# A change to a kernel

A Trainium2 kernel in raw Bass. Each change is traced through the code before it is run; then its result is given, and at the end why.

## The inputs

From the reference program:

~~~python
D_MODEL = 1024
BATCH = 1
SEQ = 1024
DEPTH = 1
DEC_BATCH = 1
DEC_SEQ = 256
PAST_LEN = 128
GRID_W = 64
CHUNK = 128
A_GROUPS = 4
A_WIDTH = 512
A_GC = A_WIDTH // A_GROUPS
POOL_WINDOWS = (2, 4, 8, 16)
B_WIDTH = 512
B_GC = B_WIDTH // len(POOL_WINDOWS)
N_HEADS = 8
N_KV_HEADS = 2
HEAD_DIM = 64
C_WIDTH = N_HEADS * HEAD_DIM
KV_WIDTH = N_KV_HEADS * HEAD_DIM
Q_BLOCK = 128
ROPE_THETA = 10000.0
ROPE_PAIRS_AXIS = HEAD_DIM // 4
D_WIDTH = 512
CONV_W = 3
N_BRANCHES = 4
A_COLS = 2 * A_WIDTH
B_COLS = B_WIDTH
C_COLS = C_WIDTH + 2 * KV_WIDTH
D_COLS = 3 * D_WIDTH
G_COLS = N_BRANCHES * D_MODEL
OFF_A = 0
OFF_B = OFF_A + A_COLS
OFF_C = OFF_B + B_COLS
OFF_D = OFF_C + C_COLS
OFF_G = OFF_D + D_COLS
N_IN = OFF_G + G_COLS
N_EXPERTS = 16
D_FF_EXPERT = 1024
EC_CAPACITY = 2
ALPHA = (2 * DEPTH) ** 0.25
BETA = (8 * DEPTH) ** -0.25
LN_EPS = 1e-5
RMS_EPS = 1e-6
kernel_name = 'hybrid_bidir_encoder_two_groups'
_drawn_inputs = setup_inputs
def setup_inputs(seed: int = 0) -> dict:
    key = jax.random.key(seed)
    ks = iter(jax.random.split(key, 40))
    def nrm(shape, scale):
        return jax.random.normal(next(ks), shape, jnp.float32) * scale
    L, D, E, F = DEPTH, D_MODEL, N_EXPERTS, D_FF_EXPERT
    return {
        'x_prompt': nrm((BATCH, SEQ, D), 1.0),
        'x_sample': nrm((DEC_BATCH, DEC_SEQ, D), 1.0),
        'c_prompt': nrm((BATCH, D), 1.0),
        'c_sample': nrm((DEC_BATCH, D), 1.0),
        'w_ada': nrm((L, D, 6 * D), 0.5 * D ** -0.5),
        'b_ada': nrm((L, 6 * D), 0.02),
        'w_in': nrm((L, D, N_IN), D ** -0.5),
        'a_ln_g': 1.0 + nrm((L, A_WIDTH), 0.02),
        'a_ln_b': nrm((L, A_WIDTH), 0.02),
        'a_ws': nrm((L, A_GROUPS, CHUNK, CHUNK), CHUNK ** -0.5),
        'a_bs': 1.0 + nrm((L, A_GROUPS, CHUNK), 0.02),
        'b_wg': nrm((L, len(POOL_WINDOWS), B_GC, B_GC), B_GC ** -0.5),
        'b_scale': 1.0 + nrm((L, B_WIDTH), 0.02),
        'c_q_g': 1.0 + nrm((L, HEAD_DIM), 0.02),
        'c_k_g': 1.0 + nrm((L, HEAD_DIM), 0.02),
        'd_conv': nrm((L, CONV_W, D_WIDTH), CONV_W ** -0.5),
        'p_a': nrm((L, A_WIDTH, D), A_WIDTH ** -0.5),
        'p_b': nrm((L, B_WIDTH, D), B_WIDTH ** -0.5),
        'p_c': nrm((L, C_WIDTH, D), C_WIDTH ** -0.5),
        'p_d': nrm((L, D_WIDTH, D), D_WIDTH ** -0.5),
        'w_o': nrm((L, D, D), BETA * D ** -0.5),
        'ln1_g': 1.0 + nrm((L, D), 0.02),
        'ln1_b': nrm((L, D), 0.02),
        'r_w': nrm((L, D, E), D ** -0.5),
        'r_b': nrm((L, E), 0.01),
        'e_w1': nrm((L, E, D, F), D ** -0.5),
        'e_w3': nrm((L, E, D, F), D ** -0.5),
        'e_w2': nrm((L, E, F, D), BETA * F ** -0.5),
        'ln2_g': 1.0 + nrm((L, D), 0.02),
        'ln2_b': nrm((L, D), 0.02),
    }
def setup_inputs(seed=0):
    import zlib
    import numpy as np
    out = dict(_drawn_inputs(seed))
    spreads = {}
    factors = {'b_ada': 4.297,
     'a_ln_g': 64.0,
     'a_ln_b': 64.0,
     'a_bs': 60.763,
     'b_scale': 50.0,
     'c_q_g': 48.327,
     'c_k_g': 48.604,
     'ln1_g': 7.636,
     'ln1_b': 7.703,
     'r_b': 64.0,
     'ln2_g': 7.608,
     'ln2_b': 8.024,
     'r_w': 4.212,
     'e_w1': 4.263,
     'e_w3': 3.973,
     'e_w2': 3.961}
    for name, (base, spread) in spreads.items():
        noise = np.random.default_rng([zlib.crc32(name.encode()), seed]).standard_normal(out[name].shape)
        drawn = base * np.exp(spread * noise) if base else spread * noise
        out[name] = __import__('jax').numpy.asarray(drawn.astype(out[name].dtype))
    for name, factor in factors.items():
        out[name] = (out[name] * factor).astype(out[name].dtype)
    return out
~~~

## The kernel

This version passes the check below. Parts that the changes do not touch are left out, as marked.

~~~python
import itertools
from contextlib import ExitStack
import numpy as np
import concourse.bass as bass
from concourse import mybir
F32 = mybir.dt.float32
U32 = mybir.dt.uint32
ALU = mybir.AluOpType
ACT = mybir.ActivationFunctionType
AX = mybir.AxisListType
ds = bass.ds
P = 128
T_PROMPT, T_SAMPLE = 1024, 256
# ... lines 14 to 17 left out
D = 1024
KD = D // P
W_BR = 512
KB = W_BR // P
# ... lines 22 to 29 left out
NE = 16
CAP_P, CAP_S = 2 * T_PROMPT // NE, 2 * T_SAMPLE // NE
CAP = CAP_P + CAP_S
# ... lines 33 to 40 left out
class Chain:
    def __init__(self, eng, sem):
        self.eng, self.sem, self.n, self.base = eng, sem, 0, 0
    def did(self, instruction):
        instruction.then_inc(self.sem, 1)
        self.n += 1
    def settle(self):
        self.eng.wait_ge(self.sem, self.base + self.n)
    def enter(self, i, per_turn):
        self.before, self.per = self.n, per_turn
        self.base, self.n = self.before + i * per_turn, 0
# ... lines 52 to 54 left out
def build(nc, x, c, w_ada, b_ada, w_in, a_ln_g, a_ln_b, a_ws, a_bs, b_wg, b_scale, c_q_g, c_k_g,
          d_conv, p_all, w_o, ln1_g, ln1_b, r_w, r_b, e_w1, e_w3, e_w2, ln2_g, ln2_b,
          rope, inv_count, out):
    with ExitStack() as ctx:
        def sb(name, shape, dt=F32):
            return ctx.enter_context(nc.sbuf_tensor(name, shape, dt))
        def sem(name):
            return ctx.enter_context(nc.semaphore(name))
        def sems(names):
            return [sem(name) for name in names.split()]
# ... lines 65 to 85 left out
        RQ = sb("RQ", [P, 8960])
        RV = sb("RV", [P, 5120])
        RY = sb("RY", [P, 5120])
        RW = sb("RW", [P, 3072])
        RT = sb("RT", [P, 7040])
        RC = sb("RC", [P, 2048])
# ... lines 92 to 120 left out
        PS = ctx.enter_context(nc.psum_tensor("PS", [P, 8, 512], F32))
# ... lines 122 to 138 left out
        HT, KH = T // 2, KD // 2
# ... lines 140 to 148 left out
        s2, s3, s4 = (RT[:, 4288 + 512 * i:4800 + 512 * i].rearrange("p (k n) -> p k n", k=KH) for i in range(3))
# ... lines 150 to 168 left out
        sums, inverse = small[:, 32:36], small[:, 36:40]
# ... lines 170 to 193 left out
        PT, ST = T_PROMPT // P, T_SAMPLE // P
# ... lines 195 to 200 left out
        affT = RT[0:TK, 0:HALF]
# ... lines 202 to 204 left out
        lpart_ps, lpart_sb = PS[:, 6, 128:256], RT[:, 5120:5248]
# ... lines 206 to 208 left out
        top_v, top_f = RT[0:TK, 512:640], RT[0:TK, 640:768]
        top_i = sb("top_i", [TK, CAP_P], U32)
        top_ranks = RT[:, 768:960].rearrange("p (a n) -> p a n", a=2)
        first_wins, index_gap = RT[:, 960:960 + NE], RT[:, 976:976 + NE]
        idx_p, idx_s = sb("idx_p", [P, NE], U32), sb("idx_s", [CAP_S, NE], U32)
        gate_p, gate_s = sb("gate_p", [P, NE]), sb("gate_s", [P, NE])
        get_idx_p, get_idx_s = sb("get_idx_p", [P, 1], U32), sb("get_idx_s", [CAP_S, 1], U32)
        add_idx_p, add_idx_s = sb("add_idx_p", [P, 1], U32), sb("add_idx_s", [P, 1], U32)
        QW = D // 4
# ... lines 218 to 220 left out
        w_half = [RV[:, 0:4096].rearrange("p (k n) -> p k n", k=KD)]
        w_half += [R1[:, 4096 * c:4096 * c + 4096].rearrange("p (k n) -> p k n", k=KD) for c in (4, 3, 2, 1, 0)]
        xg_p, xg_s = RQ[:, 0:D], RQ[0:CAP_S, D:2 * D]
        xgT, gT = (RQ[:, 2048 + 1280 * i:3328 + 1280 * i].rearrange("p (k n) -> p k n", k=KD) for i in range(2))
        g2_p, g2_s = RQ[:, 4608:4608 + D], RQ[:, 5632:5632 + QW]
        out_p, out_s = RQ[:, 5888:6912], RQ[:, 6912:6912 + QW]
        silu = [RQ[:, 7168 + CAP * s:7168 + CAP * (s + 1)] for s in range(2)]
        xt_p = PS[:, 0:2, :].rearrange("p a (b n) -> p (a b) n", n=P)
        xt_s = PS[:, 2, 0:KD * CAP_S].rearrange("p (k n) -> p k n", k=KD)
# ... lines 230 to 235 stand in the diff
        ln2g_b, ln2b_b = row(RY, 0), row(RY, 1)
        y_in = [row(RT, 1 + i) for i in range(5)] + [row(RW, i) for i in range(3)] + [row(RC, i) for i in range(ST)]
        chosen_in, y_spent = row(RY, 2), [row(RY, 3), row(RY, 4)]
        Y_LOADS = ((0,), (1,), (2, 3), (4, 5), (6, 7), (8, 9))
        nth_last = lambda i: i if i < PT else i + 1
        mod2_by_feature, mod2_rows_turned = sems("mod2_by_feature mod2_rows_turned")
        mod2_rows_copied, mod2_rows_stored = sems("mod2_rows_copied mod2_rows_stored")
        row_constants_in, w_o_in, x1_scaled = sems("row_constants_in w_o_in x1_scaled")
        sample_rows_in, router_w_in = sems("sample_rows_in router_w_in")
        y_row_stored, h2_row_stored = [sem("y_row_stored0"), sem("y_row_stored1")], [sem("h2_row_stored0"), sem("h2_row_stored1")]
        merged_tile_taken, w_o_product_done, y_gated, x_added = sems("merged_tile_taken w_o_product_done y_gated x_added")
        var2_ready, rstd2_ready, x1_ready, h2_ready = sems("var2_ready rstd2_ready x1_ready h2_ready")
        h2_turned, h2T_copied, logits_done, logit_max_ready = sems("h2_turned h2T_copied logits_done logit_max_ready")
        route_exp_done, affinity_ready, affinity_turned = sems("route_exp_done affinity_ready affinity_turned")
        affinity_copied = sem("affinity_copied")
        top_found, top_turned, top_copied, ramp_and_half2_reversed = sems("top_found top_turned top_copied ramp_and_half2_reversed")
        choice_ready, sample_choice_ready, sample_y_kept = sems("choice_ready sample_choice_ready sample_y_kept")
        sample_ab_done, sample_silu_done, sample_g_ready = sems("sample_ab_done sample_silu_done sample_g_ready")
        sample_g_turned, sample_gT_ready = sems("sample_g_turned sample_gT_ready")
        affT_filled, router_zeroed, logit_parts_done = sems("affT_filled router_zeroed logit_parts_done")
# ... lines 256 to 269 stand in the diff
        pair_weights_in, p_tiles_in = [sem("pair_weights_in0"), sem("pair_weights_in1")], sem("p_tiles_in")
        weight_sums_ready, token_sums_ready = sems("weight_sums_ready token_sums_ready")
        p_sums_ready, y_sums_ready = sems("p_sums_ready y_sums_ready")
        block_done, block_used, gate_ready, merge_added, conv_taken, conv_done = sems("block_done block_used gate_ready merge_added conv_taken conv_done")
        spatial_done, spatial_used, ya_ready = sems("spatial_done spatial_used ya_ready")
        pooled_by_pool, pooled_by_dve = sems("pooled_by_pool pooled_by_dve")
        branch_constants_in = sem("branch_constants_in")
        scores_done, score_max_ready, exp_done = sems("scores_done score_max_ready exp_done")
        inverse_ready, scaled_by_pool, scaled_by_act, prob_turned = sems("inverse_ready scaled_by_pool scaled_by_act prob_turned")
        probT_by_act, probT_by_dve, weighted_done, y_c_ready = sems("probT_by_act probT_by_dve weighted_done y_c_ready")
# ... lines 280 to 283 left out
        def gate_pairs(branch):
            return [Pair("gate", (COL_G + branch * D + 256 * i, COL_G + branch * D + 256 * i + P), 2 * i, branch, i) for i in range(4)]
# ... lines 286 to 301 left out
        def next_block(banks):
            bank = min(range(banks), key=lambda i: last_in_bank[i])
# ... lines 304 to 308 left out
        P_USE = ("p11", "p21", "p22", "p12")
# ... lines 310 to 341 left out
        setup_rows_in, silu_c_done, setup_rows_turned = sems("setup_rows_in silu_c_done setup_rows_turned")
        columns_ready = sem("columns_ready")
        w_ada_in = [sem(f"w_ada_in{m}") for m in range(4)]
        mod_ready_to_multiply, mod_parts_done = sems("mod_ready_to_multiply mod_parts_done")
        mod_parts_copied = sem("mod_parts_copied")
        mod_summed, mod_ready = sems("mod_summed mod_ready")
# ... lines 348 to 350 left out
        ws_in_sem, ws_turned = sems("ws_in_sem ws_turned")
        x_tile_in = [sem("x_tile_in0"), sem("x_tile_in1")]
        var_ready, rstd_ready, xh_ready, xh_turned = sems("var_ready rstd_ready xh_ready xh_turned")
        h_tile_ready, h_joined = sems("h_tile_ready h_joined")
        z1_done, z2_done, z3_done, z_copied, v_gelu_ready = sems("z1_done z2_done z3_done z_copied v_gelu_ready")
        qk_rotated, v_normed, v_ready, qk_turned, qk_copied = sems("qk_rotated v_normed v_ready qk_turned qk_copied")
        vector_own, pool_own = sems("vector_own pool_own")
        block = ctx.enter_context(nc.Block())
# ... lines 359 to 388 left out
        def _(sp):
# ... lines 390 to 460 left out
            sp.dma_start(wo_first, w_o[0:D - P, :].rearrange("(k p) n -> p k n", p=P)).then_inc(w_o_in, 16)
            sp.dma_start(wo_last, w_o[D - P:D, :]).then_inc(w_o_in, 16)
# ... lines 463 to 472 left out
            everywhere(sh2_b[1], mod_rows[1, D:2 * D]).then_inc(sample_rows_in, 16)
            everywhere(sc2_b[1], mod_rows[1, 2 * D:3 * D]).then_inc(sample_rows_in, 16)
# ... lines 475 to 481 left out
            def rows_turn(i, more, between=None):
                for s in range(2):
                    t = 2 * i + s
                    at = sp.snap(256 * i + P * s) if not isinstance(i, int) else 256 * i + P * s
                    if more:
                        sp.wait_ge(x_added, t + 1)
                        sp.dma_start(x_row[s], x[ds(at + 256, P), :]).then_inc(x_tile_in[s], 16)
                    sp.wait_ge(x1_scaled, t + 1)
                    sp.dma_start(y_rows[ds(at, P), :], xa_row[s]).then_inc(y_row_stored[s], 16)
# ... lines 491 to 494 left out
                    sp.dma_start(h2_rows[ds(at, P), :], h2_row[s]).then_inc(h2_row_stored[s], 16)
            HALVES = ((e_w1, 0), (e_w3, 0), (e_w1, 512), (e_w3, 512), (e_w2, 0), (e_w2, 512))
            def load_half(e, c):
                w, lo = HALVES[c]
                sp.dma_start(w_half[c], w[ds(e, 1), :, lo:lo + 512].rearrange("a (k p) n -> p (a k) n", p=P)) \
                  .then_inc(expert_half_in[c], 16)
# ... lines 501 to 520 left out
            for part in (1, 2):
                load_half(0, part)
# ... lines 523 to 531 left out
            for part in (3, 4, 5):
                load_half(0, part)
            everywhere(g2_p, mod_rows[0, 3 * D:4 * D]).then_inc(last_rows_in, 16)
            for j in range(4):
                sp.dma_start(g2_s[32 * j:32 * j + 32, :], mod_rows[1, 3 * D + QW * j:3 * D + QW * (j + 1)]
                             .rearrange("(a n) -> a n", a=1).to_broadcast([32, QW])).then_inc(last_rows_in, 16)
            for s in range(ST):
# ... lines 539 to 546 left out
            sp.wait_ge(sample_ab_done, 1)
            for part in range(4):
                load_half(1, part)
            sp.wait_ge(w2_product_done, 3)
# ... lines 551 to 558 stand in the diff
                sp.dma_start(y_in[t], y_rows[P * t:P * t + P, :]).then_inc(y_landed[t][0], 16)
            for t in range(PT):
                if t == PT - 2:
                    sp.wait_ge(out_s_added, 16 * NE)
                    for i in range(PT, TILES):
                        sp.dma_start(y_in[i], y_rows[P * i:P * i + P, :]).then_inc(y_landed[i][0], 16)
                sp.wait_ge(last_ready, t + 1)
# ... lines 566 to 575 stand in the diff
            columns = itertools.cycle(range(16))
            def carrier():
                at = next(columns)
                own.did(pool.tensor_tensor(carried[:, at:at + 1], half[:, 0:1], half[:, 1:2], ALU.add))
# ... lines 580 to 591 left out
            def turn(i, ahead, front=False):
                for s in range(2):
# ... lines 594 to 599 left out
                    pool.tensor_copy(hT[:, :, ds(i * 256 + s * P, P)], h_tile[s]).then_inc(h_joined, 1)
# ... lines 601 to 605 left out
                    v = vln[:, ds(t, 1), :].rearrange("p a n -> p (a n)")
# ... lines 607 to 634 left out
            for g, w in ((0, WINDOWS[0]), (2, WINDOWS[2])):
# ... lines 636 to 645 left out
                src, dst, a = sum_a, sum_b, 1
                while 2 * a < w:
                    own.settle()
                    own.did(pool.tensor_tensor(dst[:, 2 * a:n - 2 * a], src[:, a:n - 3 * a], src[:, 3 * a:n - a], ALU.add))
                    src, dst, a = dst, src, 2 * a
# ... lines 651 to 659 left out
                for at, lo, m in SEGS:
                    pool.tensor_tensor(y1[:, g, lo + 8:lo + m - 8], src[:, at + 8:at + m - 8], z_pad[:, at + 8:at + m - 8],
                                       ALU.subtract).then_inc(pooled_by_pool, 1)
# ... lines 663 to 666 left out
            def take(i, s):
                carrier()
                pool.tensor_copy(m_tile[s], merged[:, :, ds(256 * i + P * s, P)]).then_inc(merged_tile_taken, 1)
# ... lines 670 to 698 left out
            def gather_first(dst, rows, idx, kept, wait, count):
                indexed(0, ((idx[:, :], kept),), wait, count)
                pool.indirect_dma_start(out=dst, out_offset=None, in_=rows,
                                        in_offset=bass.IndirectOffsetOnAxis(ap=idx[:, 0:1], axis=0)).then_inc(rows_gathered, 16)
            def gather(e, wait, count):
                indexed(e, ((get_idx_p[:, :], idx_p), (get_idx_s[:, :], idx_s)), wait, count)
                for dst, idx in ((xg_p, get_idx_p), (xg_s, get_idx_s)):
                    pool.indirect_dma_start(out=dst, out_offset=None, in_=h2_rows,
                                            in_offset=bass.IndirectOffsetOnAxis(ap=idx[:, 0:1], axis=0)).then_inc(rows_gathered, 16)
            def scatter(e, first=False):
                for idx, kept, ready, added, src, dst in (
# ... lines 710 to 715 left out
                    pool.indirect_dma_start(out=dst, out_offset=bass.IndirectOffsetOnAxis(ap=idx[:, 0:1], axis=0),
                                            in_=src, in_offset=None, compute_op=ALU.add).then_inc(added, 16)
# ... lines 718 to 733 left out
            with pool.Fori(2, NE - 1) as e:
                own.enter(e - 2, per)
# ... lines 736 to 742 left out
            indexed(NE - 1, ((add_idx_p[:, :], idx_p),), out_p_added, 16 * (NE - 1))
            pool.indirect_dma_start(out=chosen_in, out_offset=None, in_=y_rows,
                                    in_offset=bass.IndirectOffsetOnAxis(ap=add_idx_p[:, 0:1], axis=0)).then_inc(rows_gathered, 16)
# ... lines 746 to 749 left out
            pool.indirect_dma_start(out=y_rows.rearrange("t (q n) -> (t q) n", n=QW), out_offset=bass.IndirectOffsetOnAxis(ap=add_idx_s[:, 0:1], axis=0),
                                    in_=out_s, in_offset=None, compute_op=ALU.add).then_inc(out_s_added, 16)
            last_power(PT - 1)
            power2(var3_ready, rstd3_ready, ln_cols(2, 1), PT + 1)
# ... lines 754 to 760 stand in the diff
        def _(act):
            act.wait_ge(setup_rows_in, 64)
            act.activation(rows_in[0:16, :], rows_in[0:16, :], ACT.Silu).then_inc(silu_c_done, 1)
            def keep_part1(m):
# ... lines 765 to 767 left out
                act.activation(part_sb[m % 2], part_ps[m % 2], ACT.Copy).then_inc(mod_parts_copied, 1)
# ... lines 769 to 774 left out
            def modulate(i, s, group):
                t = 2 * i + s
                act.wait_ge(xh_turned, t + 1)
                if not (isinstance(i, int) and i == 0):
# ... lines 779 to 781 left out
            def keep_qk(i, s, turned=tp):
                act.wait_ge(qk_turned, 2 * i + s + 1)
                act.activation(qT[:, :, ds(i * 256 + s * P, P)], turned[s][:, 0:4, :], ACT.Copy)
                act.activation(kT[:, :, ds(i * 256 + s * P, P)], turned[s][:, 4:6, :], ACT.Copy).then_inc(qk_copied, 1)
            def exp(st):
                v = st.n % 2
                for u in range(2):
# ... lines 789 to 791 left out
                    act.activation(st.prob(u), score_ps[u][:, 0:st.keys], ACT.Exp,
                                   bias=small[:, u:u + 1], scale=HD ** -0.5,
                                   accum_out=sums[:, 2 * v + u:2 * v + u + 1]).then_inc(exp_done, 1)
            def scale(st):
# ... lines 796 to 798 left out
                act.activation(p, p, ACT.Copy, scale=inverse[:, 2 * v + 1:2 * v + 2]).then_inc(scaled_by_act, 1)
            def turn(i, group):
                first = isinstance(i, int) and i == 0
                for s in range(2):
# ... lines 803 to 806 left out
                    act.activation(z_qkv[s][:, 0:512], z1, ACT.Copy).then_inc(z_copied, 1)
# ... lines 808 to 810 left out
                    act.activation(z_qkv[s][:, 512:768], z2, ACT.Copy).then_inc(z_copied, 1)
# ... lines 812 to 843 left out
            def copy_turned(st):
                for f, (u, b0, nb, bank) in enumerate(st.fills[:st.half]):
# ... lines 846 to 848 left out
                    act.activation(probT[st.n % 2][:, b0:b0 + nb, st.heads[u] // 4, :],
                                   PS[:, bank, 0:nb * P].rearrange("p (b n) -> p b n", n=P), ACT.Copy).then_inc(probT_by_act, 1)
            def keep_part(st):
# ... lines 852 to 859 left out
                act.activation(part2_sb, part2_ps[not st.prompt], ACT.Copy).then_inc(mod_parts_copied, 1)
# ... lines 861 to 869 left out
            def pair(pr):
                curve = {"gate": ACT.Sigmoid, "u": ACT.Gelu_apprx_tanh}.get(pr.kind)
                m, src, _ = pr.block["P1"]
# ... lines 873 to 880 left out
                act.activation(part_of(pr, c2), src, ACT.Copy).then_inc(block_used, 1)
                if not pr.n:
                    act.wait_ge(mod2_rows_turned, 1)
                    act.activation(rows_in[0:64, :], modr_ps, ACT.Copy).then_inc(mod2_rows_copied, 1)
# ... lines 885 to 890 left out
                if pr.both:
                    m, src, _ = pr.block["Q1"]
# ... lines 893 to 895 left out
                    act.activation(part_of(pr, d2), src, ACT.Copy).then_inc(block_used, 1)
                if pr.mixed:
                    for q, name in enumerate(MIX):
                        m, src, _ = pr.block[name]
                        act.wait_ge(block_done, m + 1)
                        act.wait_ge(block_used, m)
                        act.activation(quarter_of(y1, q // 2, q % 2), src, ACT.Copy, scale=colT[:, 76 + q // 2:77 + q // 2]).then_inc(block_used, 1)
            for pr in pairs:
                pair(pr)
            def route(part, t):
                s, sample = t % 2, t >= PT
                if part == "x1":
# ... lines 908 to 910 left out
                    act.activation(xa_row[s], (x1s_row if sample else x1_row)[s], ACT.Copy, scale=ALPHA).then_inc(x1_scaled, 1)
                elif part == "h":
# ... lines 913 to 915 left out
                    act.activation(h2sT if sample else h2T[s], h2ts_ps if sample else h2t_ps, ACT.Copy).then_inc(h2T_copied, 1)
                elif part == "part":
                    act.wait_ge(logit_parts_done, t + 1)
                    act.activation(lpart_sb, lparts_ps if sample else lpart_ps, ACT.Copy).then_inc(logit_parts_copied, 1)
                elif part == "aff":
                    act.wait_ge(affinity_turned, t + 1)
                    row, col = t * P // HALF * 32, t * P % HALF
                    act.activation(affT[row:row + NE, col:col + P], affT_ps[row:row + NE, :], ACT.Copy).then_inc(affinity_copied, 1)
# ... lines 924 to 928 left out
            act.activation(m_tile[0], merged[:, :, 0:P], ACT.Copy).then_inc(first_merged_tile_taken, 1)
            act.wait_ge(affT_filled, 1)
            route("x1", 0)
            for t in range(PT - 2):
# ... lines 933 to 936 left out
                route("part", t)
# ... lines 938 to 941 left out
            route("part", PT - 2)
# ... lines 943 to 945 left out
            act.activation(m_tile[1], merged[:, :, T - P:T], ACT.Copy).then_inc(merged_tile_taken, 1)
# ... lines 947 to 950 left out
            route("part", PT - 1)
# ... lines 952 to 959 left out
            for s in range(ST):
                act.wait_ge(w_o_product_done, PT + s + 1)
                act.activation(x1s_row[s], y_ps[s], ACT.Copy).then_inc(sample_y_kept, 1)
            def silu_of(e, j, n):
# ... lines 964 to 970 stand in the diff
                if more:
                    act.wait_ge(xg_p_turned, e + 2)
                    act.activation(xgT[:, :, 0:CAP_P], xt_p, ACT.Copy).then_inc(xgT_p_copied, 1)
            route("x1", PT)
            act.wait_ge(xg_p_turned, 1)
            act.activation(xgT[:, :, 0:CAP_P], xt_p, ACT.Copy).then_inc(xgT_p_copied, 1)
            silu_of(0, 0, CAP_P)
            route("h", PT)
            route("part", PT)
# ... lines 980 to 986 left out
            route("part", PT + 1)
            silu_of(0, 4, CAP_P)
            route("exp", PT + 1)
            silu_of(0, 5, CAP_P)
            route("aff", PT + 1)
            silu_of(0, 6, CAP_P)
            silu_of(0, 7, CAP_P)
            act.wait_ge(sample_ab_done, 1)
            act.wait_ge(gT_ready, 8)
            act.activation(silu_s, abs_ps[:, 0, :], ACT.Silu).then_inc(sample_silu_done, 1)
            act.wait_ge(xg_p_turned, 2)
# ... lines 998 to 1003 stand in the diff
            def squared(i):
                act.wait_ge(y_mean_ready, i + 1)
                if i >= 2:
                    act.wait_ge(y_squared, i - 1)
                act.activation(y_spent[i % 2], y_in[i], ACT.Square, bias=last_cols(i)[:, 1:2], accum_out=last_cols(i)[:, 2:3]).then_inc(y_squared, 1)
# ... lines 1009 to 1027 left out
        @block.vector
        def _(dve):
            own = Chain(dve, vector_own)
            def norm_stats(src, cols, bn, n):
                for j in range(n // 512):
                    own.did(dve.bn_stats(bn[:, 6 * j:6 * j + 6], src[:, 512 * j:512 * j + 512]))
# ... lines 1034 to 1042 left out
            def ln_x_apply(s, tile_before, rs_count, first):
# ... lines 1044 to 1047 left out
                dve.tensor_scalar(xh[s], x_in[s], cols[:, 0:1], cols[:, 7:8], ALU.subtract, ALU.mult).then_inc(xh_ready, 1)
# ... lines 1049 to 1079 left out
            def invert(st, u):
                at = 2 * (st.n % 2) + u
                dve.wait_ge(exp_done, 2 * st.n + u + 1)
                dve.reciprocal(inverse[:, at:at + 1], sums[:, at:at + 1]).then_inc(inverse_ready, 1)
# ... lines 1084 to 1170 left out
            def copy_turned(st, f):
                u, b0, nb, bank = st.fills[st.half + f]
# ... lines 1173 to 1212 left out
            def summed(pr, name):
                m, src, _ = pr.block[name]
# ... lines 1215 to 1232 left out
            def gated(pr, k):
# ... lines 1234 to 1242 left out
                else:
                    m, src, _ = pr.block[P_USE[k]]
# ... lines 1245 to 1251 left out
            def p_summed(pr, name):
                m, src, _ = pr.block[name]
# ... lines 1254 to 1272 left out
            def y_block_sums(b):
                y, sums, half = y_of[b], y_sums[b], KB // 2
# ... lines 1275 to 1313 left out
            def pooling(g):
# ... lines 1315 to 1325 left out
                src, dst, a = sum_a, sum_b, 1
                while 2 * a < w:
                    own.settle()
                    own.did(dve.tensor_tensor(dst[:, 2 * a:n - 2 * a], src[:, a:n - 3 * a], src[:, 3 * a:n - a], ALU.add))
                    src, dst, a = dst, src, 2 * a
# ... lines 1331 to 1428 left out
            def stats(src, cols, done):
# ... lines 1430 to 1435 left out
                dve.tensor_scalar(cols[:, 7:8], cols[:, 1:2], LN_EPS, None, ALU.add).then_inc(done, 1)
# ... lines 1437 to 1440 left out
            def spread(dst, cols, offset, done):
                dve.scalar_tensor_tensor(out=dst, in0=dst, scalar=cols[:, 7:8], in1=offset,
                                         op0=ALU.mult, op1=ALU.add).then_inc(done, 1)
# ... lines 1444 to 1536 left out
            def share_sum(j):
                f, bank = 2 * j + 2, 2 * j
                dve.wait_ge(gate_ready, GATES + 2 * j + 2)
                dve.wait_ge(merged_tile_taken, TILES - 1)
                own.did(dve.tensor_tensor(share_gate, share_gate, PS[:, bank:bank + 2, T_SAMPLE:2 * T_SAMPLE], ALU.mult))
# ... lines 1542 to 1545 left out
            for r in range(0, CAP_P, 8):
                sort_round(slice(0, 64), HALF, r, CAP_P)
# ... lines 1548 to 1557 left out
            own.did(dve.tensor_tensor(index_gap, top_ranks[:, 1, 0:NE], flip_ps[:, 1, :], ALU.subtract))
            dve.tensor_tensor(gate_p[:, :], top_ranks[:, 0, 0:NE], flip_ps[:, 0, :], ALU.max).then_inc(choice_ready, 1)
            own.settle()
            own.did(dve.tensor_tensor(index_gap, index_gap, first_wins, ALU.mult))
# ... lines 1562 to 1568 stand in the diff
                if not (isinstance(e, int) and e == 0):
                    dve.wait_ge(out_s_added, 16 * e)
                dve.scalar_tensor_tensor(out=out_s, in0=os_ps, scalar=gate_s[:, ds(e, 1)], in1=g2_s,
                                         op0=ALU.mult, op1=ALU.mult).then_inc(out_s_ready, 1)
            def prompt_out(e, done, between=None):
                for h in range(2):
                    if h and between:
                        between()
                    dve.wait_ge(w2_product_done, done + h)
                    if h == 0 and not (isinstance(e, int) and e == 0):
                        dve.wait_ge(out_p_added, 16 * e)
                    last = dve.scalar_tensor_tensor(out=out_p[:, 512 * h:512 * h + 512], in0=op_ps[h], scalar=gate_p[:, ds(e, 1)],
                                                    in1=g2_p[:, 512 * h:512 * h + 512], op0=ALU.mult, op1=ALU.mult)
                    if h == 0:
                        own.did(last)
                last.then_inc(out_p_ready, 1)
# ... lines 1585 to 1597 stand in the diff
            sample_norm(1, 0)
            gated_silu(0, 0, CAP_P)
            sample_norm(1, 1)
# ... lines 1601 to 1612 left out
            for r in (0, 8):
                sort_round(slice(64, 96), T_SAMPLE, r, CAP_S)
            gated_silu(0, 6, CAP_P)
            for r in (16, 24):
                sort_round(slice(64, 96), T_SAMPLE, r, CAP_S)
# ... lines 1618 to 1626 left out
            dve.tensor_copy(gate_s[:, :], top_ranks[:, 0, 64:64 + NE]).then_inc(sample_choice_ready, 1)
            dve.tensor_scalar(idx_q[:, :], top_ranks[:, 1, 64:64 + NE], 4.0, quarter[:, 0:1], ALU.mult, ALU.add).then_inc(sample_choice_ready, 1)
            dve.tensor_copy(idx_s[:, :], top_ranks[0:CAP_S, 1, 64:64 + NE]).then_inc(sample_choice_ready, 1)
            dve.wait_ge(last_rows_in, 80)
            def sample_g():
                xs_copied(0)
                dve.wait_ge(sample_silu_done, 1)
                dve.tensor_tensor(silu_s, silu_s, abs_ps[:, 1, :], ALU.mult).then_inc(sample_g_ready, 1)
                dve.wait_ge(sample_g_turned, 1)
                dve.tensor_copy(gT[:, :, CAP_P:CAP].rearrange("p (q c) n -> p c q n", c=2), gs_ps).then_inc(sample_gT_ready, 1)
            prompt_out(0, 1, sample_g)
            dve.wait_ge(sample_choice_ready, 1)
            sample_out(0, 3)
# ... lines 1640 to 1647 stand in the diff
                dve.tensor_scalar(last_cols(i)[:, 1:2], last_cols(i)[:, 0:1], -1.0 / D, None, ALU.mult).then_inc(y_mean_ready, 1)
            def centred(i):
                dve.wait_ge(y_squared, i + 1)
                dve.tensor_scalar(last_cols(i)[:, 3:4], last_cols(i)[:, 2:3], 1.0 / D, LN_EPS, ALU.mult, ALU.add).then_inc(var3_ready, 1)
                y = y_in[i]
                dve.scalar_tensor_tensor(out=y, in0=y, scalar=last_cols(i)[:, 1:2], in1=ln2g_b,
                                         op0=ALU.add, op1=ALU.mult).then_inc(y_centred, 1)
            def finished(i):
                dve.wait_ge(rstd3_ready, nth_last(i) + 1)
                dve.wait_ge(y_centred, i + 1)
                y = y_in[i]
                dve.scalar_tensor_tensor(out=y, in0=y, scalar=last_cols(i)[:, 3:4], in1=ln2b_b,
# ... lines 1660 to 1666 stand in the diff
                own.did(dve.scalar_tensor_tensor(out=out_p[:, cols], in0=op_ps[h], scalar=gate_p[:, NE - 1:NE], in1=g2_p[:, cols],
                                                 op0=ALU.mult, op1=ALU.mult))
                own.settle()
                own.did(dve.tensor_tensor(out_p[:, cols], out_p[:, cols], chosen_in[:, cols], ALU.add))
                own.settle()
                own.did(dve.bn_stats(bn2[:, 6 * h:6 * h + 6], out_p[:, cols]))
            for j in range(KD):
# ... lines 1674 to 1692 left out
                elif j == 7:
                    finished(3)
                    mean(6)
                    centred(5)
# ... lines 1697 to 1703 stand in the diff
            finished(7)
            chosen_half(0)
            chosen_half(1)
# ... lines 1707 to 1712 left out
            centre(out_p, out_p, cols, ln2g_b)
# ... lines 1714 to 1716 left out
            spread(out_p, cols, ln2b_b, last_ready)
# ... lines 1718 to 1721 left out
        @block.tensor
        def _(pe):
# ... lines 1724 to 1779 left out
            def turn(i, more=True):
                first = isinstance(i, int) and i == 0
                for s in range(2):
# ... lines 1783 to 1786 left out
                    for dst, lo, n, done, freed, cnt in ((z1, 0, 512, z1_done, z_copied, 2 * t - 1), (z2, 512, 256, z2_done, z_copied, 2 * t),
# ... lines 1788 to 1790 left out
                        elif dst is not z1:
                            pe.wait_ge(wz_in[1 if dst is z2 else 2], 16)
# ... lines 1793 to 1797 left out
                        last.then_inc(done, 1)
# ... lines 1799 to 2027 left out
            def share(f, at={}):
                bank = f - 2
# ... lines 2030 to 2033 left out
                if bank < 4:
                    pe.wait_ge(y_gated, PT - 1 if bank < 2 else PT)
# ... lines 2036 to 2066 left out
            def turn_xp(e):
                pe.wait_ge(rows_gathered, 32 * e + (32 if not isinstance(e, int) or e else 16))
# ... lines 2069 to 2078 left out
            def gated_pair(e, j, m, n, wait):
                c = 2 * (j // 4) + m
                if wait and j % 4 == 0:
                    pe.wait_ge(expert_half_in[c], 16 * e + 16)
                for k in range(KD):
                    last = pe.matmul(ab_ps[j % 2][:, m, 0:n], w_half[c][:, k, (j % 4) * P:(j % 4 + 1) * P], xgT[:, k, 0:n],
                                     start=k == 0, stop=k == KD - 1)
                return last
            def sample_product(e):
                for k in range(KD):
                    for j in range(4):
                        last = pe.matmul(os_ps[32 * j:32 * j + 32, :], gT[:, k, CAP_P:CAP], w_half[4 + j // 2][:, k, QW * (j % 2):QW * (j % 2) + QW],
                                         start=k == 0, stop=k == KD - 1)
                last.then_inc(w2_product_done, 1)
            def prompt_product(e, between=None, at={}):
                for h in range(2):
                    if h and between:
                        between()
                    for k in range(KD):
                        if (h, k) in at:
# ... lines 2099 to 2104 stand in the diff
                for j in range(KD):
                    pe.wait_ge(gT_ready, 8 * e + j - 1)
# ... lines 2107 to 2112 stand in the diff
                pe.wait_ge(out_s_ready, e)
                for h in range(2):
# ... lines 2115 to 2122 stand in the diff
                pe.transpose(top_ps[:, 1, 64:96], top_f[64:96, :], ident[64:96, 64:96]).then_inc(top_turned, 1)
            between = {
                (0, 1): lambda: turn_h(0, PT, h2s_row, h2ts_ps), (1, 0): lambda: logits_part(0, PT, [h2sT, h2sT], lparts_ps),
# ... lines 2126 to 2128 left out
            pe.wait_ge(sample_y_kept, ST)
            turn_xp(0)
            pe.wait_ge(xgT_p_copied, 1)
            for j in range(KD):
                if j >= 2:
                    pe.wait_ge(gT_ready, j - 1)
                for m in range(2):
                    last = gated_pair(0, j, m, CAP_P, True)
                    if m:
                        last.then_inc(ab_done, 1)
                    if (j, m) in between:
                        between[j, m]()
            turn_top()
            for h in range(2):
                pe.wait_ge(expert_half_in[4 + h], 16)
            pe.wait_ge(gT_ready, 8)
            pe.wait_ge(choice_ready, 2)
            def sample_gated():
# ... lines 2147 to 2155 left out
                last.then_inc(sample_ab_done, 1)
            def turn_sample_g():
                pe.wait_ge(sample_g_ready, 1)
# ... lines 2159 to 2212 left out
~~~

## The check

Each version is built for the chip and then run in the instruction-level simulator with its race detector on. The run must end, and the outputs must be finite and agree with the reference within bounds. A version can fail by a data race, a semaphore race, a deadlock, NaN or inf, wrong values, a read of memory that it has not written, or a refusal by the build. The simulator fills memory that was never written with NaN and refuses most reads of bytes that still belong to an earlier tile. The race detector takes semaphore waits and drains, with what follows from them, as order. Queue order serves between TensorE's matmuls and transposes, except in the row-tile case below; on another engine it does not order a compute instruction's write after an earlier compute instruction's read, whatever the distance. It also counts as data races, when nothing orders them, two engines on one PSUM bank and 32-partition quadrant, reads included; two matmuls from different row tiles of one tiling mode into one bank and quadrant; and two Pool instructions in which different Q7 cores both read or both write the same 16 partitions, the cores being counted from each operand's start partition. A wait on an engine's compute instruction covers its earlier compute instructions. Most reads of SBUF or PSUM bytes last written under another tensor's name are refused, padding included.

## Change 1, to the kernel above

~~~diff
--- before.py
+++ after.py
@@ -230,6 +230,18 @@
         ab_ps = [PS[:, 3 + s, 0:2 * CAP].rearrange("p (a n) -> p a n", a=2) for s in range(2)]
         op_ps = [PS[:, 5 + h, :] for h in range(2)]
         os_ps = PS[:, 7, 0:QW]
+        HP, HF = P // 2, KD // 2
+        block_ps = [PS[:, bank, :] for bank in (0, 1, 5, 6)]
+        w2_sum = [r.rearrange("p (k n) -> p k n", k=HF) for r in (RT[:, 0:2048], RT[:, 2048:4096], RT[:, 4096:6144], RC[:, :])]
+        g_sum = [RW[:, 2048 + 256 * i:2304 + 256 * i].rearrange("p (k n) -> p k n", k=HF) for i in range(4)]
+        first_and_u3, right_cols, left_cols, crossed6_5 = (RW[:, 512 * i:512 * i + 512] for i in range(4))
+        crossed3_1 = RT[:, 6144:6656]
+        g11, g12 = gT[:, 0:HF, 0:HP], gT[:, HF:KD, 0:HP]
+        g21, g22 = gT[:, 0:HF, HP:P], gT[:, HF:KD, HP:P]
+        u11, u21 = w_half[4][:, 0:HF, :], w_half[4][:, HF:KD, :]
+        u12, u22 = w_half[5][:, 0:HF, :], w_half[5][:, HF:KD, :]
+        silus_before = lambda e: 0 if isinstance(e, int) and e == 0 else 13 * e - 5
+        w2_before = lambda e: 5 * e - 2
         abs_ps = PS[:, 3, :].rearrange("p (m n) -> p m n", m=2)
         silu_s = RQ[:, 7488:7488 + QW]
         gs_ps = PS[:, 4, 0:QW].rearrange("p (c q n) -> p c q n", c=2, q=4)
@@ -256,14 +268,14 @@
         logit_parts_copied, first_merged_tile_taken = sems("logit_parts_copied first_merged_tile_taken")
         expert_half_in = [sem(f"expert_half_in{c}") for c in range(6)]
         rows_gathered, xg_p_turned, xgT_p_copied, xgT_s_copied = sems("rows_gathered xg_p_turned xgT_p_copied xgT_s_copied")
-        ab_done, silu_done, gT_ready, w2_product_done = sems("ab_done silu_done gT_ready w2_product_done")
+        ab_done, silu_or_part_copied, gT_ready, w2_product_done = sems("ab_done silu_or_part_copied gT_ready w2_product_done")
         out_p_ready, out_s_ready, last_rows_in = sems("out_p_ready out_s_ready last_rows_in")
         out_p_added, out_s_added = sems("out_p_added out_s_added")
         xg_s_turned = sem("xg_s_turned")
         y_tile_in, out_stored = [sem(f"y_tile_in{i}") for i in range(len(Y_LOADS))], sem("out_stored")
         y_landed = [(y_tile_in[n], 16 * len(group)) for n, group in enumerate(Y_LOADS) for i in group]
         last_gains_in = sem("last_gains_in")
-        chosen_rows_stored, sample_stored = sems("chosen_rows_stored sample_stored")
+        final_rows_stored, w2_sums_ready = sems("final_rows_stored w2_sums_ready")
         y_summed, y_mean_ready, y_squared, var3_ready = sems("y_summed y_mean_ready y_squared var3_ready")
         rstd3_ready, y_centred, last_ready = sems("rstd3_ready y_centred last_ready")
         h_kept_moved = sem("h_kept_moved")
@@ -551,8 +563,8 @@
             for part in (4, 5):
                 load_half(1, part)
             with sp.Fori(2, NE) as e:
-                for part, (done, n) in enumerate(((ab_done, 4), (ab_done, 4), (ab_done, 8), (ab_done, 8), (w2_product_done, 2), (w2_product_done, 3))):
-                    sp.wait_ge(done, (8 * e - 8 if done is ab_done else 3 * e - 3) + n)
+                for part, (done, n) in enumerate(((ab_done, 4), (ab_done, 4), (ab_done, 8), (ab_done, 8), (w2_product_done, 3), (w2_product_done, 5))):
+                    sp.wait_ge(done, (8 * e - 8 if done is ab_done else w2_before(e - 1)) + n)
                     load_half(e, part)
             sp.wait_ge(out_p_added, 16 * (NE - 1))
             for t in range(PT):
@@ -566,10 +578,9 @@
                 sp.dma_start(out[P * t:P * t + P, :], y_in[t]).then_inc(out_stored, 16)
             for t in range(PT, TILES):
                 sp.wait_ge(last_ready, nth_last(t) + 1)
-                sp.dma_start(out[P * t:P * t + P, :], y_in[t]).then_inc(sample_stored, 16)
+                sp.dma_start(out[P * t:P * t + P, :], y_in[t]).then_inc(final_rows_stored, 16)
             sp.wait_ge(out_stored, 16 * PT)
-            sp.wait_ge(sample_stored, 16 * ST)
-            sp.wait_ge(chosen_rows_stored, 16)
+            sp.wait_ge(final_rows_stored, 16 * ST + 16)
         @block.gpsimd
         def _(pool):
             own = Chain(pool, pool_own)
@@ -754,7 +765,7 @@
             pool.wait_ge(out_stored, 16 * PT)
             pool.wait_ge(last_ready, PT + 1)
             pool.indirect_dma_start(out=out, out_offset=bass.IndirectOffsetOnAxis(ap=add_idx_p[:, 0:1], axis=0),
-                                    in_=out_p, in_offset=None).then_inc(chosen_rows_stored, 16)
+                                    in_=out_p, in_offset=None).then_inc(final_rows_stored, 16)
             for i in range(PT, TILES):
                 last_power(i)
         @block.scalar
@@ -964,7 +975,7 @@
                 act.wait_ge(ab_done, 8 * e + j + 1)
                 if not (isinstance(e, int) and e == 0 and j < 2):
                     act.wait_ge(gT_ready, 8 * e + j - 1)
-                act.activation(silu[j % 2][:, 0:n], ab_ps[j % 2][:, 0, 0:n], ACT.Silu).then_inc(silu_done, 1)
+                act.activation(silu[j % 2][:, 0:n], ab_ps[j % 2][:, 0, 0:n], ACT.Silu).then_inc(silu_or_part_copied, 1)
             def expert(e, more):
                 for j in range(KD):
                     silu_of(e, j, CAP)
@@ -998,6 +1009,11 @@
             act.activation(xgT[:, :, 0:CAP_P], xt_p, ACT.Copy).then_inc(xgT_p_copied, 1)
             with act.Fori(1, NE - 1) as e:
                 expert(e, True)
+                for block, src, dst, to in ((2, block_ps[0][0:HP, :], first_and_u3, 0), (2, block_ps[0][0:HP, :], crossed3_1, HP),
+                                            (4, block_ps[2][0:HP, :], crossed6_5, HP), (4, block_ps[2][HP:P, :], crossed6_5, 0),
+                                            (5, block_ps[3][HP:P, :], crossed3_1, 0)):
+                    act.wait_ge(w2_product_done, w2_before(e) + block)
+                    act.activation(dst[to:to + HP, :], src, ACT.Copy).then_inc(silu_or_part_copied, 1)
             def summed(i):
                 act.wait_ge(*y_landed[i])
                 act.activation(y_in[i], y_in[i], ACT.Copy, accum_out=last_cols(i)[:, 0:1]).then_inc(y_summed, 1)
@@ -1562,7 +1578,7 @@
             own.settle()
             dve.tensor_tensor(idx_p[:, :], index_gap, flip_ps[:, 1, :], ALU.add).then_inc(choice_ready, 1)
             def gated_silu(e, j, n):
-                dve.wait_ge(silu_done, 8 * e + j + 1)
+                dve.wait_ge(silu_or_part_copied, silus_before(e) + j + 1)
                 dve.tensor_tensor(gT[:, j, 0:n], silu[j % 2][:, 0:n], ab_ps[j % 2][:, 1, 0:n], ALU.mult).then_inc(gT_ready, 1)
             def sample_out(e, done):
                 dve.wait_ge(w2_product_done, done)
@@ -1585,13 +1601,61 @@
             def xs_copied(e):
                 dve.wait_ge(xg_s_turned, e + 1)
                 dve.tensor_copy(xgT[:, :, CAP_P:CAP], xt_s).then_inc(xgT_s_copied, 1)
-            def expert(e, more, between=None):
+            def w2_sums(e, i):
+                dst = w2_sum[i]
+                a, b = ((u12, u11), (u22, w2_sum[0]), (u22, u12), (u21, w2_sum[1]))[i]
+                if i == 0:
+                    for c in (4, 5):
+                        dve.wait_ge(expert_half_in[c], 16 * e + 16)
+                else:
+                    dve.wait_ge(w2_sums_ready, 8 * e - 8 + i)
+                dve.tensor_tensor(dst, a, b, ALU.subtract).then_inc(w2_sums_ready, 1)
+            def g_sums(e):
+                s1, s2, s3, s4 = g_sum
+                dve.wait_ge(gT_ready, 8 * e + 8)
+                dve.tensor_tensor(s3, g11, g21, ALU.subtract).then_inc(w2_sums_ready, 1)
+                dve.tensor_tensor(s1, g21, g22, ALU.add).then_inc(w2_sums_ready, 1)
+                dve.wait_ge(w2_sums_ready, 8 * e - 8 + 6)
+                dve.tensor_tensor(s2, s1, g11, ALU.subtract).then_inc(w2_sums_ready, 1)
+                dve.wait_ge(w2_sums_ready, 8 * e - 8 + 7)
+                dve.tensor_tensor(s4, g12, s2, ALU.subtract).then_inc(w2_sums_ready, 1)
+            def blocks_out(e):
+                low, high = slice(0, HP), slice(HP, P)
+                done, copied = w2_before(e), silus_before(e) + 8
+                dve.wait_ge(w2_product_done, done + 2)
+                dve.wait_ge(silu_or_part_copied, copied + 2)
+                own.did(dve.tensor_tensor(first_and_u3[high, :], crossed3_1[high, :], block_ps[0][high, :], ALU.add))
+                dve.wait_ge(silu_or_part_copied, copied + 3)
+                own.settle()
+                own.did(dve.tensor_tensor(first_and_u3[high, :], first_and_u3[high, :], crossed6_5[high, :], ALU.add))
+                dve.wait_ge(w2_product_done, done + 4)
+                own.settle()
+                own.did(dve.tensor_tensor(right_cols, first_and_u3, block_ps[2], ALU.add))
+                own.did(dve.tensor_tensor(left_cols, first_and_u3, block_ps[1], ALU.add))
+                dve.wait_ge(silu_or_part_copied, copied + 4)
+                own.settle()
+                own.did(dve.tensor_tensor(right_cols[low, :], right_cols[low, :], crossed6_5[low, :], ALU.add))
+                dve.wait_ge(out_p_added, 16 * e)
+                own.did(dve.scalar_tensor_tensor(out=out_p[:, 0:512], in0=left_cols, scalar=gate_p[:, ds(e, 1)],
+                                                 in1=g2_p[:, 0:512], op0=ALU.mult, op1=ALU.mult))
+                dve.wait_ge(w2_product_done, done + 5)
+                own.settle()
+                own.did(dve.tensor_tensor(right_cols[low, :], right_cols[low, :], block_ps[3][low, :], ALU.add))
+                dve.wait_ge(silu_or_part_copied, copied + 5)
+                own.settle()
+                own.did(dve.tensor_tensor(right_cols[low, :], right_cols[low, :], crossed3_1[low, :], ALU.add))
+                own.settle()
+                dve.scalar_tensor_tensor(out=out_p[:, 512:D], in0=right_cols, scalar=gate_p[:, ds(e, 1)],
+                                         in1=g2_p[:, 512:D], op0=ALU.mult, op1=ALU.mult).then_inc(out_p_ready, 1)
+            def expert(e):
                 for j in range(KD):
                     gated_silu(e, j, CAP)
-                if more:
-                    xs_copied(e + 1)
-                sample_out(e, 3 * e + 1)
-                prompt_out(e, 3 * e + 2, between)
+                    if 3 <= j < 7:
+                        w2_sums(e, j - 3)
+                g_sums(e)
+                xs_copied(e + 1)
+                sample_out(e, w2_before(e) + 1)
+                blocks_out(e)
             for piece in range(4):
                 sample_norm(0, piece)
             dve.wait_ge(choice_ready, 2)
@@ -1640,8 +1704,8 @@
             xs_copied(1)
             dve.wait_ge(last_gains_in, 32)
             with dve.Fori(1, NE - 1) as e:
-                own.enter(e - 1, 1)
-                expert(e, True)
+                own.enter(e - 1, 8)
+                expert(e)
                 own.leave(NE - 2)
             def mean(i):
                 dve.wait_ge(y_summed, i + 1)
@@ -1660,7 +1724,7 @@
                                          op0=ALU.mult, op1=ALU.add).then_inc(last_ready, 1)
             def chosen_half(h):
                 cols = slice(512 * h, 512 * h + 512)
-                dve.wait_ge(w2_product_done, 3 * NE - 1 + h)
+                dve.wait_ge(w2_product_done, w2_before(NE - 1) + 2 + h)
                 if not h:
                     dve.wait_ge(out_p_added, 16 * (NE - 1))
                     dve.wait_ge(rows_gathered, 32 * NE + 16)
@@ -1697,7 +1761,7 @@
                     finished(4)
                     mean(7)
             centred(6)
-            sample_out(NE - 1, 3 * NE - 2)
+            sample_out(NE - 1, w2_before(NE - 1) + 1)
             finished(5)
             centred(7)
             finished(6)
@@ -2099,6 +2163,20 @@
                             at[h, k]()
                         last = pe.matmul(op_ps[h], gT[:, k, 0:CAP_P], w_half[4 + h][:, k, :], start=k == 0, stop=k == KD - 1)
                     last.then_inc(w2_product_done, 1)
+            def block_products(e):
+                s1, s2, s3, s4 = g_sum
+                t1_, t2_, t3_, t4_ = w2_sum
+                for n, (dst, low, high, sums) in enumerate(zip(block_ps, ((g11, u11), (g12, u21), (s2, t2_)), ((s3, t3_), (g22, t4_), (s1, t1_)), (5, 5, 7))):
+                    pe.wait_ge(w2_sums_ready, 8 * e - 8 + sums)
+                    for k in range(HF):
+                        for at, (g, w) in ((0, low), (HP, high)):
+                            last = pe.matmul(dst[at:at + HP, :], g[:, k, :], w[:, k, :], start=k == 0, stop=k == HF - 1)
+                    last.then_inc(w2_product_done, 1)
+                pe.wait_ge(w2_sums_ready, 8 * e)
+                for k in range(HF // 2):
+                    for at, kk in ((0, k), (HP, HF // 2 + k)):
+                        last = pe.matmul(block_ps[3][at:at + HP, :], s4[:, kk, :], u22[:, kk, :], start=k == 0, stop=k == HF // 2 - 1)
+                last.then_inc(w2_product_done, 1)
             def expert(e, more):
                 pe.wait_ge(xgT_p_copied, e + 1)
                 pe.wait_ge(xgT_s_copied, e + 1)
@@ -2107,6 +2185,7 @@
                     for m in range(2):
                         last = gated_pair(e, j, m, CAP, True)
                     last.then_inc(ab_done, 1)
+                pe.wait_ge(out_p_ready, e)
                 if more:
                     turn_xp(e + 1)
                     turn_xs(e + 1)
@@ -2115,8 +2194,11 @@
                     pe.wait_ge(expert_half_in[4 + h], 16 * e + 16)
                 pe.wait_ge(gT_ready, 8 * e + 8)
                 sample_product(e)
-                pe.wait_ge(out_p_ready, e)
-                prompt_product(e)
+                if more:
+                    pe.wait_ge(xgT_p_copied, e + 2)
+                    block_products(e)
+                else:
+                    prompt_product(e)
             def turn_top():
                 pe.wait_ge(top_found, 2)
                 pe.transpose(top_ps[:, 0, 64:96], top_v[64:96, :], ident[64:96, 64:96])
~~~

### Trace

1. The diff, hunk by hunk.
- Layout: `block_ps` takes PSUM banks 0, 1, 5, 6. `w2_sum` takes RT 0:6144 and RC, `g_sum` takes RW 2048:3072, four 512-column buffers take RW 0:2048, and `crossed3_1` takes RT 6144:6656. `silus_before` and `w2_before` are new counts.
- Semaphores: `silu_done` becomes `silu_or_part_copied`; `w2_sums_ready` is new; two final store semaphores merge into `final_rows_stored`.
- SP: the load waits for parts 4 and 5 become 3 and 5 past `w2_before(e - 1)`.
- ACT: five copies out of PSUM follow each looped expert.
- DVE: `w2_sums`, `g_sums`, `blocks_out`, and `own.enter(e - 1, 8)`.
- PE: `block_products`; the `out_p_ready` wait moves ahead of `turn_xp`; there is a new wait on `xgT_p_copied`.

2. Is the algebra right? t1=u12-u11, t2=u22-t1, t3=u22-u12, t4=u21-t2; s3=g11-g21, s1=g21+g22, s2=s1-g11, s4=g12-s2. Bank 0 holds P1=g11·u11 low and P7=s3·t3 high. Bank 1 holds P2=g12·u21 low and P4=g22·t4 high. Bank 5 holds P6=s2·t2 low and P5=s1·t1 high. Bank 6 holds the two halves of P3=s4·u22. Then left low = P1+P2, left high = P1+P7+P6+P4, right high = P1+P7+P6+P5, and right low = P1+P6+P5+P3. These are the four Winograd blocks, with the sign of t4 matching an addition. The values are correct.

3. Do the counts hold? Expert 0 gives 8 silus, and `silus_before(1)`=8. Each turn adds 8+5=13, so `silus_before(2)`=21 and `silus_before(15)`=190=8+14·13. The W2 count after expert 0 is 3 = `w2_before(1)`. Each turn adds 1+4, so expert 15 starts at 73, its sample is 74, and its halves are 75 and 76, matching `w2_before(NE - 1) + 2 + h`. `w2_sums_ready` gains 4 (t), then s3=5, s1=6, s2=7, s4=8. `block_products` waits 5, 5, 7, then 8e. The `own.did` calls in `blocks_out` number 8, equal to the turn size.

4. Can weights be overwritten early? For e=2, part 4 waits 3+3=6: sample 4, block 0 at 5, block 1 at 6. The last PE reader of `w_half[4]` is block 1 (u21), and PE waited for sum 5 before it, so DVE's t1 and t4 reads are done too. Part 5 waits 8, the u22 product. Both are ordered.

5. Does moving `pe.wait_ge(out_p_ready, e)` create a cycle? At e=2 PE needs DVE to have finished expert 1. That needs expert 1's products, already issued, ACT's copies, and the scatter of expert 0. Part of Pool's scatter body and the helper `indexed` are left out, but on the printed lines none of these depends on PE's turn 2. At e=1 it needs only `prompt_out(0)`. The merged store semaphore is waited only at its full 16·2+16=48, so the mix of increments cannot satisfy it early.

6. Are banks 0 and 1 free? `turn_xp(e+1)` writes them and ACT copies them to xgT. PE waits `xgT_p_copied` at e+2 before the block products. The next `turn_xp` comes after `out_p_ready`, whose DVE instruction followed all five ACT copies. This is ordered, and banks 5 and 6 for expert 15 rely on the same wait.

7. Are the new SBUF bytes free? RT 768:960 (`top_ranks`) is last read by the copy into `idx_s`. A gather through `idx_s` precedes `xg_s_turned`, which DVE waits for in `xs_copied(0)`; the count inside `indexed` is not printed. At the end SP reloads RT and RW after `out_p_added` 240, which follows `out_p_ready` 15. Earlier users of RW and RC are in omitted lines, so no finding rests on them.

8. Do ACT and DVE meet in a PSUM bank and quadrant during the recombination? Number ACT's copies: 1 and 2 read `block_ps[0][0:HP, :]`; 3 reads `block_ps[2][0:HP, :]` into `crossed6_5` high; 4 reads `block_ps[2][HP:P, :]` into `crossed6_5` low; 5 reads `block_ps[3][HP:P, :]`.
- First DVE add: it reads `block_ps[0][high, :]`, quadrants 2 and 3, while copies 1 and 2 read quadrants 0 and 1. It also waits for copied+2. This is separate.
- Later bank 6 read: DVE takes `[low, :]` and copy 5 takes high. The quadrants differ.
- Bank 5: `own.did(dve.tensor_tensor(right_cols, first_and_u3, block_ps[2], ALU.add))` reads all four quadrants.

9. What orders that bank 5 read after copy 4? At e=1, copied = 8+8 = 16. Before `right_cols` DVE has waited for `silu_or_part_copied` ≥ 19 (copy 3), `w2_product_done` ≥ 7, and its own settle. `dve.wait_ge(silu_or_part_copied, copied + 4)`, value 20, stands after both the `right_cols` and `left_cols` adds. So copy 4 may still be reading bank 5, partitions 64 to 127. In the other direction, copy 4 waits only for `w2_product_done` ≥ 7, which copy 3 has already satisfied, and nothing of DVE's. Neither access is ordered with the other.

10. Does it matter that both are reads? The Trainium skill's PSUM page says that ScalarE and VectorE on one bank and quadrant collide, read against read included, and the check counts such a pair. Quadrants 2 and 3 of bank 5 are shared. In time it is also likely: copy 3's increment releases DVE just as ACT starts copy 4. The order is missing on every schedule, from the first looped turn.

11. Remaining places. DVE's `dve.tensor_tensor(right_cols[low, :], right_cols[low, :], crossed6_5[low, :], ALU.add)` follows the copied+4 wait, so the SBUF data is right. The SBUF operands of each DVE add start in the same quadrant, and each add has at most one PSUM input. The two column tiles of each product bank lie in different quadrants, so their `start` flags do not disturb each other.

12. Weighing. Algebra, counts, weight reloads and the moved wait all close. The fault is the bank 5 pair: ACT's copy of P5 against DVE's full-bank add, held only by copied+3. A PSUM bank conflict reported as a data race at expert 1 is the forecast.

Verdict before the run: it fails with a data race (chance of passing: 4 in 100).

### Result

The version failed with a data race.

~~~text
PsumBankConflict: PSUM bank conflict (core 0): DVE READ(PS) and the earlier Activation READ(PS) both use PSUM bank 5, partitions 64-95, and nothing orders them: the earlier instruction is Activation instruction #582 and engine DVE is only synchronized with Activation instructions through #581.
Prior Instruction I-2416 : ACT Activation wait:S[w2_product_done]>=R[Activation_tmp_2411] out=[dt.float32@RW_set+1536:[[3072, 64], [1, 512]]] in=[dt.float32@PS_set+264704:[[4096, 64], [1, 512]], 0, 1, 0] func=ActivationFunctionType.Copy  update:S[silu_or_part_copied]++1
Current Instruction I-6100 : DVE TensorTensor wait:S[vector_own]>=R[DVE_tmp_6097] out=[dt.float32@RW_set+512:[[3072, 128], [1, 512]]] in=[dt.float32@RW_set:[[3072, 128], [1, 512]], dt.float32@PS_set+2560:[[4096, 128], [1, 512]]] op=AluOpType.add  update:S[vector_own]++1
~~~

## Trying a fix

Steps 8 to 10 found this. DVE #I-6100, the `right_cols` add, reads bank 5 while Activation #582, copy 4 (I-2416), reads partitions 64 to 127; DVE holds only #581, copy 3. The `copied + 4` wait must precede that add; no other printed PSUM read needs it.

~~~diff
--- before.py
+++ after.py
@@ -1630,8 +1630,8 @@
                 own.did(dve.tensor_tensor(first_and_u3[high, :], first_and_u3[high, :], crossed6_5[high, :], ALU.add))
                 dve.wait_ge(w2_product_done, done + 4)
+                dve.wait_ge(silu_or_part_copied, copied + 4)
                 own.settle()
                 own.did(dve.tensor_tensor(right_cols, first_and_u3, block_ps[2], ALU.add))
                 own.did(dve.tensor_tensor(left_cols, first_and_u3, block_ps[1], ALU.add))
-                dve.wait_ge(silu_or_part_copied, copied + 4)
                 own.settle()
                 own.did(dve.tensor_tensor(right_cols[low, :], right_cols[low, :], crossed6_5[low, :], ALU.add))
~~~

With copies 3 and 4 both complete before `right_cols`, no ACT access to bank 5 is open beside DVE's. Copy 4 needs only `w2_product_done`, so the moved wait adds no cycle, and no count changes. Copy 5 reads bank 6 high while DVE reads it low. The remaining risk is a second fault hidden behind the first, in omitted users of RW, RC or RT; the printed orders close, so a pass is likely. Chance of passing: 86 in 100.

The patched version failed with a semaphore race.

~~~text
SemaphoreRace: SP (I-482) increments semaphore 174:final_rows_stored from 16 to 32 and is not ordered after Pool (I-12195)'s wait for it >= 16, which can be met by Pool (I-1030) (incremented it to 16) and also by this update: on hardware the wait may pass after either.
~~~

### A second try, on top of the first

The bank 5 fault is gone; one it hid shows. Pool's I-12195 waits for `final_rows_stored` >= 16, and SP's I-482 lifts it from 16 to 32 unordered after that wait. No printed line is that wait; it is likely added for Pool's own DMA, whose `.then_inc(final_rows_stored, 16)` is I-1030. The merge set it off: either SP's store or Pool's scatter can supply the 16. A repair must leave Pool's DMA its own semaphore. Splitting the merge costs one more, and 174 plus the printed later names nears the limit of 256. `out_stored` can carry the sample stores instead: Pool waits for its 16 * PT before `last_power(i)` for tile 8, likely the source of `rstd3_ready` 10, which `finished(8)` needs before `last_ready` 10 releases SP. The closing wait must then count `TILES` stores.

~~~diff
--- before.py
+++ after.py
@@ -579,7 +579,7 @@
             for t in range(PT, TILES):
                 sp.wait_ge(last_ready, nth_last(t) + 1)
-                sp.dma_start(out[P * t:P * t + P, :], y_in[t]).then_inc(final_rows_stored, 16)
-            sp.wait_ge(out_stored, 16 * PT)
-            sp.wait_ge(final_rows_stored, 16 * ST + 16)
+                sp.dma_start(out[P * t:P * t + P, :], y_in[t]).then_inc(out_stored, 16)
+            sp.wait_ge(out_stored, 16 * TILES)
+            sp.wait_ge(final_rows_stored, 16)
         @block.gpsimd
         def _(pool):
~~~

Only Pool's scatter now raises `final_rows_stored`, so both waits for 16 have one source. `out_stored` rises past 128 only by stores released after Pool's wait for 128, and SP's last wait counts all 160. The semaphore total is unchanged. The risk is an omitted waiter on `out_stored` or an omitted body that breaks the chain through `last_power`. The run had reached the final stores, so an earlier fault is unlikely. Chance of passing: 88 in 100.

The patched version passed the check.

The run confirms that the version passes with both patches, though it was not run on a chip. It cures the semaphore race: the wait for 16 now has one source. The merge is kept in another form, with SP's stores on `out_stored`. The first patch also holds `left_cols`, which reads bank 1, behind copy 4, an overlap given up. The origin of Pool's wait remains a guess, and the chain through `last_power` a guess at left-out lines.

## Why change 1 failed

The first rule is the check's, and the Trainium skill's PSUM page agrees: ScalarE and VectorE on one bank and quadrant collide, read against read included, with error 1004 and mostly wrong data for the readers. A chip is exposed too whenever the two reads overlap in time; not run. Before the change, the looped expert had no ACT copies of product banks.

The second rule, on semaphore races: for a wait for at least a count, an increment it did not count makes no semaphore race if ordered after the wait or after the increments it counted. SP's sample stores had neither order against Pool's wait. `sample_stored` and `chosen_rows_stored` had kept the two sources apart.

The trace in hindsight. The forecast was right for the first run. Step 9 decided it, and step 8 supplied the shared quadrants. One phrase in step 10 is too loose to carry its "likely": "copy 3's increment releases DVE just as ACT starts copy 4". That increment releases the SBUF add of `crossed6_5[high, :]` into `first_and_u3`; an `own.settle()` follows before bank 5 is read. The missing order stands, but overlap in time is less sure than "likely".

Step 5 was wrong in "The merged store semaphore is waited only at its full 16·2+16=48": Pool waits for it at 16, and the second run failed there. Recounting 190, 73 to 76 and eight `own.did` calls gives the same values. Steps 5 and 7 touch left-out lines, parts of the Pool bodies and earlier RW and RC users, and said so; the patched version passed with both as they were.

To carry over. When one engine copies half of a PSUM bank and another reads the whole bank, check that each copy that shares a quadrant with the full read is ordered before it or after it, even though both only read; a wait before the full read must count the last such copy that it is meant to follow. When two semaphores are merged, check each wait on either against increments from both sources, not only the last full count.
